# A change to a kernel

A Trainium2 kernel in raw Bass. Each change is traced through the code before it is run; then its result is given, and at the end why.

## The inputs

From the reference program:

~~~python
D_MODEL = 1024
BATCH = 1
SEQ = 256
DEPTH = 1
GRID_W = 64
CTX_LEN = 256
HEAD_DIM = 64
ROPE_THETA = 10000.0
NORM_EPS = 1e-6
Q_BLOCK = 128
DIFF_HEADS = 4
DIFF_V_DIM = 2 * HEAD_DIM
DIFF_WIDTH = DIFF_HEADS * DIFF_V_DIM
GQA_Q_HEADS = 8
GQA_KV_HEADS = 2
GQA_GROUP = GQA_Q_HEADS // GQA_KV_HEADS
GQA_WIDTH = GQA_Q_HEADS * HEAD_DIM
MIX_WIDTH = DIFF_WIDTH + GQA_WIDTH
GQA_KV_WIDTH = GQA_KV_HEADS * HEAD_DIM
IN_COLS = 3 * DIFF_WIDTH + GQA_WIDTH + 2 * GQA_KV_WIDTH
_IN_SPLITS = (DIFF_WIDTH, 2 * DIFF_WIDTH, 3 * DIFF_WIDTH,
              3 * DIFF_WIDTH + GQA_WIDTH, 3 * DIFF_WIDTH + GQA_WIDTH + GQA_KV_WIDTH)
PEER_HEADS = 8
PEER_N_KEYS = 128
PEER_N_EXPERTS = PEER_N_KEYS * PEER_N_KEYS
PEER_QUERY_DIM = 256
PEER_HALF = PEER_QUERY_DIM // 2
PEER_TOPK = 16
PEER_CHUNK = 128
DEPTH_2 = 2
MIX_WIDTH_2 = D_MODEL
FOURIER_WIDTH = MIX_WIDTH_2 // 2
N_HEADS = (MIX_WIDTH_2 - FOURIER_WIDTH) // HEAD_DIM
N_KV_HEADS = 2
KV_GROUP = N_HEADS // N_KV_HEADS
BLOCK = 128
def setup_inputs(seed=0):
    out = dict(first_inputs(seed))
    for name, value in second_inputs(seed + 1).items():
        if name != "x":
            out[name + "_2"] = value
    return out
def setup_inputs(seed=0):
    import zlib
    import numpy as np
    out = dict(_drawn_inputs(seed))
    spreads = {}
    factors = {'norm1_g': 8.0,
     'norm2_g': 8.0,
     'diff_lq1': 8.0,
     'diff_lq2': 3.224,
     'diff_subln_g': 7.713,
     'gqa_q_norm_g': 8.0,
     'gqa_k_norm_g': 8.0,
     'peer_wq': 3.511,
     'peer_subkeys': 3.488,
     'peer_u': 3.946,
     'peer_v': 3.521,
     'norm1_2': 3.694,
     'b_fourier_2': 3.774,
     'q_norm_2': 8.0,
     'k_norm_2': 8.0,
     'sink_2': 8.0,
     'g_fourier_out_2': 6.167,
     'g_attn_out_2': 5.327,
     'norm2_2': 5.524,
     'conv_b_2': 5.462}
    for name, (base, spread) in spreads.items():
        noise = np.random.default_rng([zlib.crc32(name.encode()), seed]).standard_normal(out[name].shape)
        drawn = base * np.exp(spread * noise) if base else spread * noise
        out[name] = __import__('jax').numpy.asarray(drawn.astype(out[name].dtype))
    for name, factor in factors.items():
        out[name] = (out[name] * factor).astype(out[name].dtype)
    return out
~~~

## The kernel

This version passes the check below. Parts that the changes do not touch are left out, as marked.

~~~python
from contextlib import ExitStack
import numpy as np
import concourse.bass as bass
from concourse import mybir
F32 = mybir.dt.float32
F32R = mybir.dt.float32r
U32 = mybir.dt.uint32
ALU = mybir.AluOpType
ACT = mybir.ActivationFunctionType
AX = mybir.AxisListType
P = 128
D = 1024
S = 256
NC = S // P
KD = D // P
# ... lines 16 to 33 left out
MOD_A = 4
# ... lines 35 to 42 left out
IN_PIECES = (4, 2, 4, 4, 4)
# ... lines 44 to 82 left out
    out, at = {}, 0
# ... lines 84 to 92 left out
TB = 4
IN_CHUNKS = ((0, 1, 2, 3), (0, 1, 2, 3), (2, 3), (2, 3), (0, 1, 2, 3))
# ... lines 95 to 106 left out
    def run(self, ins, settle=False):
        ins.then_inc(self.sem, 1)
        self.n += 1
        self.eng.wait_ge(self.sem, self.base + self.n)
        if settle:
            self.eng.sem_inc(self.passed, 1)
# ... lines 113 to 118 left out
def program(nc, x, ctx, const, lpar, b1w, wq, sk, uv, lw, out):
    with ExitStack() as stack:
        def sb(name, shape, dt=F32):
# ... lines 122 to 125 left out
        with nc.sbuf_tensor("arena", [P, 82 * 256], F32) as arena, nc.sbuf_tensor("hT", [P, KD, S], F32) as hT, \
# ... lines 127 to 133 left out
        xr = sb("xr", [P, NC, D])
# ... lines 135 to 141 left out
        wk = sb("wk", [P, 2 * P])
        fg2 = sb("fg2", [P, D])
        rot = sb("rot", [P, 4, NC * HD])
        ps = stack.enter_context(nc.psum_tensor("ps", [P, 8, 512], F32))
# ... lines 146 to 159 left out
        ident = con("ident")
# ... lines 161 to 167 left out
        xn1 = area(8, 4, D)
        hH1 = area(24, KD, 512, of=arena_r)
# ... lines 170 to 235 left out
        junk_v = area(32, D)
        sqx = area(32, NC, D)
        junk = area(28, D)
        silu = small(8, 2)
        sil2 = small(8, 4)
        modc = small(48, 2)
        scA = small(8, 2)
        sc2 = small(8)
        ss = small(32)
# ... lines 245 to 269 left out
        hot = area(76, 512)
        repl = area(78, 256)
        cand = area(79, 256)
        zero = wk[:, 0:P]
        ones = wk[:, P:2 * P]
        rope_t = [area(26, 512), area(28, 512)]
        rope_t2 = [area(53, 512), area(55, 512)]
        const_in, const2_in, x_in, ctx_in, lpar_in, sk_in, wq_in = (sem(n) for n in (
            "const_in", "const2_in", "x_in", "ctx_in", "lpar_in", "sk_in", "wq_in"))
        slot_in = [sem(f"slot_in{i}") for i in range(RING)]
        act_step, dve_step, passed, pool_passed = sem("act_step"), sem("dve_step"), sem("passed"), sem("pool_passed")
        fills = sem("fills")
        silu_exp, silu_ready = sem("silu_exp"), sem("silu_ready")
        mod_used, modrow_out, modcol_done, mod_out, modA_ready = (sem(n) for n in (
            "mod_used", "modrow_out", "modcol_done", "mod_out", "modA_ready"))
        sq_done, var_ready, root_done = sem("sq_done"), sem("var_ready"), sem("root_done")
        rows_ready = sem("rows_ready")
        tile_done, tile_act, tile_dve = sem("tile_done"), sem("tile_act"), sem("tile_dve")
        sil4_ready, mod_sum = sem("sil4_ready"), sem("mod_sum")
        a_raw, a_hi, a_lo, a_used = sem("a_raw"), sem("a_hi"), sem("a_lo"), sem("a_used")
        n1_done, n1_hi, n1_lo = sem("n1_done"), sem("n1_hi"), sem("n1_lo")
        in_hi, in_lo, in_used = sem("in_hi"), sem("in_lo"), sem("in_used")
        proj_act, proj_dve = sem("proj_act"), sem("proj_dve")
# ... lines 293 to 333 left out
        def tile_free(pe, g, off=0):
            if g >= TB:
                prev = g - TB
                pe.wait_ge(tile_act if prev % 2 == 0 else tile_dve, off + prev // 2 + 1)
        def transposes(pe, g0, tiles, off=0, base=0):
            for i, blocks in enumerate(tiles):
                g = g0 + i
                tile_free(pe, g, off)
                for j, b in enumerate(blocks):
                    last = nc.tensor.transpose(ps[:, base + g % TB, j * P:(j + 1) * P], b, ident)
                last.then_inc(tile_done, 1)
        def leave(eng, ops, g0, parity, off=0, base=0):
            for i, parts in enumerate(ops):
                g = g0 + i
                if g % 2 != parity:
                    continue
                eng.wait_ge(tile_done, 2 * off + g + 1)
                for dst, lo, hi, scale, bias in parts:
                    src = ps[:, base + g % TB, lo:hi]
                    if parity == 0:
                        if bias is not None:
                            last = nc.scalar.activation(dst, src, ACT.Identity, bias=bias, scale=scale)
                        elif scale is not None:
                            last = nc.scalar.activation(dst, src, ACT.Copy, scale=scale)
                        else:
                            last = nc.scalar.activation(dst, src, ACT.Copy)
                    elif bias is not None:
                        last = nc.vector.tensor_scalar(dst, src, scale, bias, ALU.mult, ALU.add)
                    elif scale is not None:
                        last = nc.vector.tensor_scalar(dst, src, scale, None, ALU.mult)
# ... lines 364 to 369 stand in the diff
            return modrow[0:4, i % 2, :]
        def first_raw(p):
            return ring[:, p // 2, (2 + p % 2) * PIECE:(3 + p % 2) * PIECE]
        def first_high(act, *pieces):
            for p in pieces:
                if p % 2 == 0:
                    wait_slot(act, p // 2)
                if p >= PIECES:
                    act.wait_ge(a_used, p - PIECES + 1)
                nc.scalar.activation(wHa[p % PIECES], first_raw(p), ACT.Copy).then_inc(a_hi, 1)
        def first_rest(dve, *pieces):
            for p in pieces:
                dve.wait_ge(a_hi, p + 1)
                nc.vector.tensor_tensor(wLa[p % PIECES], first_raw(p), wHa[p % PIECES].bitcast(F32), ALU.subtract)\
                    .then_inc(a_lo, 1)
        def in_buffers(p):
            return (wH0, wL0) if p < PIECES else (wH1, wL1)
        def mod_part(dve, *parts):
            for p in parts:
                i, k = p // KD, p % KD
                acc, weight = macc[:, i % 2, :], slot(MODB_SLOT[i])[:, k, :]
                if k == 0:
                    wait_slot(dve, MODB_SLOT[i])
                    dve.wait_ge(modcol_done, max(MOD_A, MOD_A + i - 1))
# ... lines 394 to 400 left out
        IN_AT = [(b, q) for b, n in enumerate(IN_PIECES) for q in range(n)]
        def in_raw(p):
            b, q = IN_AT[p]
            return ring[:, IN_SLOT[b] % RING, q * PIECE:(q + 1) * PIECE]
        def in_high(act, *pieces):
            for p in pieces:
                b, q = IN_AT[p]
                if q == 0:
                    wait_slot(act, IN_SLOT[b])
                if p >= PIECES:
                    act.wait_ge(in_used, p - PIECES + 1)
                nc.scalar.activation(in_buffers(p)[0][p % PIECES], in_raw(p), ACT.Copy).then_inc(in_hi, 1)
        def in_rest(dve, *pieces):
            for p in pieces:
                dve.wait_ge(in_hi, p + 1)
                high, low = in_buffers(p)
                nc.vector.tensor_tensor(low[p % PIECES], in_raw(p), high[p % PIECES].bitcast(F32), ALU.subtract)\
                    .then_inc(in_lo, 1)
        def ops_qk():
            return ([[(kT[:, k, :], 0, 512, None, None)] for k in range(5)]
                    + [[(qT[:, k, :], i * S, i * S + S, None, None) for i, k in enumerate(pair)] for pair in QPAIRS])
# ... lines 422 to 435 left out
        def buffers_free(act, l, p):
            if p >= 2 + PIECES:
                act.wait_ge(piece_used, l * PL + p - PIECES + 1)
            elif l == 0 and p < 2:
                act.wait_ge(pair_free, NS + TOPK * (STAGES - 1) + 12)
            elif l == 0:
                act.wait_ge(l_half, 2)
            elif p < 2:
# ... lines 444 to 446 left out
        def weight_high(act, l, *pieces):
            for p in pieces:
# ... lines 449 to 451 left out
                elif q == 0 or l == 0 and p == 2:
                    wait_lslot(act, l, j)
                buffers_free(act, l, p)
                if P_O <= p < P_UP:
                    for kk in range(2):
                        cols_, k = slice(kk * 512, (kk + 1) * 512), 2 * q + kk
                        last = nc.scalar.activation(high_of(l, p)[:, cols_], piece_raw(p)[:, cols_], ACT.Copy,
                                                    scale=lpv(l, "gmix")[:, k:k + 1])
                    last.then_inc(w_hi, 1)
                    continue
                nc.scalar.activation(high_of(l, p), piece_raw(p), ACT.Copy).then_inc(w_hi, 1)
        def weight_rest(dve, l, *pieces):
            for p in pieces:
                dve.wait_ge(w_hi, l * PL + p + 1)
                if P_O <= p < P_UP:
# ... lines 467 to 473 left out
                    continue
# ... lines 475 to 478 left out
        def tiles_high(act, l, g0, dst, gain, tiles=range(KD)):
            for k in tiles:
                act.wait_ge(stile_done, l * S_TILES + g0 + k + 1)
                nc.scalar.activation(dst[:, k, :], stile(g0, k), ACT.Copy, scale=gain[:, k:k + 1]).then_inc(hi_out, 1)
# ... lines 483 to 542 left out
        def _(sp):
            head = CO["lam"][0]
            sp.dma_start(cst[:, 0:head], const[:, 0:head]).then_inc(const_in, 16)
            def b1_used(n):
# ... lines 547 to 549 left out
                elif n in IN_SLOT:
# ... lines 551 to 553 left out
            def l_used(l, j):
                if j == 3:
                    sp.wait_ge(yt_done, l * 2 + 2)
                elif j == 4:
# ... lines 558 to 564 left out
            for n in range(B1_SLOTS):
# ... lines 566 to 569 left out
                if n == 1:
                    sp.dma_start(ctxr, ctx.rearrange("(c p) d -> p c d", p=P)).then_inc(ctx_in, 16)
                    sp.dma_start(xr[:, :, :], x.rearrange("(c p) d -> p c d", p=P)).then_inc(x_in, 16)
# ... lines 573 to 576 left out
            sp.wait_ge(modcol_done, MOD_A + MOD_B)
            sp.dma_start(wqb[:, :, :], wq[0, :, :].rearrange("p (k n) -> p k n", k=KD)).then_inc(wq_in, 16)
            sp.wait_ge(in_used, IP)
# ... lines 580 to 600 left out
            for i in range(4):
                c, part = i % 2, slice((i // 2) * 512, (i // 2 + 1) * 512)
                sp.wait_ge(dn_out, 4 * LAYERS - 3 + i)
                sp.dma_start(out[c * P:(c + 1) * P, part], xr[:, c, part]).then_inc(out_done, 16)
            sp.wait_ge(out_done, 64)
        @block.gpsimd
        def _(pool):
            nc.gpsimd.memset(sil2[:, :, 2:4], 0.0).then_inc(fills, 1)
            nc.gpsimd.memset(zero, 0.0).then_inc(fills, 1)
            nc.gpsimd.memset(ones, 1.0).then_inc(fills, 1)
# ... lines 611 to 615 left out
            def stage(n, c):
                pool.wait_ge(ids_ready, n + 1)
                pool.sem_inc(pool_passed, 1)
                for k, at in enumerate(FIRST_SLOTS):
# ... lines 620 to 623 left out
            for k, at in enumerate(FIRST_SLOTS):
# ... lines 625 to 628 left out
                elif at == 4:
                    pool.wait_ge(mod_used, 1)
                elif at == 6:
                    pool.wait_ge(mod_used, MOD_C)
                elif at == 13:
# ... lines 634 to 636 left out
            with pool.Fori(1, PH - 1) as i:
                stage(i * 2, 0)
                stage(i * 2 + 1, 1)
            stage(STAGES - 2, 0)
            pool.wait_ge(ids_ready, STAGES)
            pool.sem_inc(pool_passed, 1)
            for k in range(TOPK):
                pool.wait_ge(pair_free, TOPK * (STAGES - 1) + FIRST_SLOTS.index(k) + 1)
# ... lines 645 to 651 stand in the diff
                for k in range(KD):
# ... lines 653 to 662 stand in the diff
                pe.wait_ge(mod_sum, KD * (i + 1))
                if i < 2:
                    nc.tensor.matmul(ps[:, bank, :], ones, macc[:, i % 2, :], start=True, stop=True).then_inc(modcol_done, 1)
                    return
                for jj in range(4):
# ... lines 668 to 679 stand in the diff
                        k, cols_ = 4 + 2 * (p % 2) + kk, slice(kk * 512, (kk + 1) * 512)
                        nc.tensor.matmul(ps[0:4, bank, :], sil4[:, k, :], wHa[p % PIECES][:, cols_],
                                         start=False, stop=False, skip_group_check=True)
                        last = nc.tensor.matmul(ps[0:4, bank, :], sil4[:, k, :], wLa[p % PIECES][:, cols_],
                                                start=False, stop=(k == KD - 1), skip_group_check=True)
# ... lines 685 to 728 stand in the diff
                        high, low = whole_high[p % PIECES][:, cols_], whole_low[p % PIECES][:, cols_]
                        rows_high = hH1[:, k, j * P:(j + 1) * P]
                        nc.tensor.matmul(dst, rows_high, high, start=(k == 0), stop=False, skip_group_check=True)
# ... lines 732 to 740 stand in the diff
            pe.wait_ge(mod_out, MOD_A + 1)
            transposes(pe, T_QK, [[krow[:, j, k * P:(k + 1) * P] for j in range(4)] for k in range(5)]
                       + [[qrow[:, j, k * P:(k + 1) * P] for k in pair for j in range(NC)] for pair in QPAIRS], base=TURN_BANK)
            pe.wait_ge(tile_act, T_BASE // 2)
            pe.wait_ge(tile_dve, T_BASE // 2)
            def scores(m):
                c, t = units()[m]
# ... lines 748 to 754 left out
            def turn(m):
# ... lines 756 to 759 left out
                for s in range(1 if t < DIFF else 2):
                    src = Pd[:, m % 2, :] if t < DIFF else E[:, m % 2, s, :]
                    for kc in range(4):
                        last = nc.tensor.transpose(ps[:, 4 + s, kc * P:(kc + 1) * P], src[:, kc * P:(kc + 1) * P], ident)
# ... lines 764 to 782 left out
            def turned(c, blocks, bank):
                for k in blocks:
                    last = nc.tensor.transpose(ps[:, bank, (k % 4) * P:(k % 4 + 1) * P], orow[:, c, k * P:(k + 1) * P], ident)
# ... lines 786 to 795 left out
            pe.wait_ge(sil4_ready, 2)
            pe.wait_ge(proj_act, 10)
            scores(0)
            pe.wait_ge(proj_act, 12)
            scores(1)
            for m in range(16):
# ... lines 802 to 806 left out
                if m in MODB_UNIT:
                    i = MODB_UNIT.index(m) + 1
                    pe.wait_ge(mod_out, MOD_A + i)
                    mod_total(i, MODB_BANK[i - 1])
                if m == 10:
                    pe.wait_ge(pv_out, 8)
                    pe.wait_ge(mod_out, MOD_A + 5)
                    turned(0, range(4, KD), 7)
                elif m == 11:
                    pe.wait_ge(rows_ready, 2)
                    pe.wait_ge(o_out, 1)
                    turned(0, range(4), 7)
                elif m == 12:
                    pe.wait_ge(o_out, 2)
                    out_sums(0, 7, 0, 1)
                elif m == 13:
                    out_sums(0, 7, 2, 3)
                    pe.wait_ge(mod_out, MOD_A + MOD_B)
                    out_sums(1, 5, 0, 1)
                elif m == 14:
                    out_sums(1, 5, 2, 3)
                    out_sums(0, 7, 4, 5)
                elif m == 15:
# ... lines 830 to 836 left out
            def norm2_tiles(c, banks):
                pe.wait_ge(rows_ready, 3 + 2 * c)
                for k in range(KD):
                    last = nc.tensor.transpose(ps[:, banks[k // 4], (k % 4) * P:(k % 4 + 1) * P],
                                               xn2[c][:, k * P:(k + 1) * P], ident)
# ... lines 842 to 858 left out
            def back_to_rows(c, banks):
                for half, bank in enumerate(banks):
# ... lines 861 to 877 left out
            pe.wait_ge(rows_ready, 4)
# ... lines 879 to 931 left out
            pe.wait_ge(mod_out, MOD_A + MOD_B + 1)
# ... lines 933 to 949 left out
            for l in range(LAYERS):
# ... lines 951 to 1068 left out
                def turned(m):
# ... lines 1070 to 1072 left out
                    for g in range(2):
                        for kc in range(NC):
                            at = (2 * g + kc) * P
                            last = nc.tensor.transpose(ps[:, 6 + m % 2, at:at + P], E2[:, m % 2, at:at + P], ident)
                    last.then_inc(l_pt, 1)
                def mix_tiles(i):
# ... lines 1079 to 1086 left out
                    for k in range(4):
                        at = half * 512 + k * P
                        last = nc.tensor.transpose(ps[:, bank, k * P:(k + 1) * P], mixr[:, c, at:at + P], ident)
                    last.then_inc(mix_tile, 1)
                def mix_products(i, chunks=range(NC)):
                    half, n, q = i // 4, (i // 2) % 2, i % 2
                    bank = MIX_BANK[half][n]
                    products(P_O + i, [
                        (ps[:, bank + c, :], mixH[:, 4 * half + 2 * q + kk, c * P:(c + 1) * P],
                         mixL[:, 4 * half + 2 * q + kk, c * P:(c + 1) * P], slice(kk * 512, (kk + 1) * 512),
                         q + kk == 0, q + kk == 2) for c in chunks for kk in range(2)], chunks[-1] == NC - 1)
                lscores(0)
                lscores(1)
                for m in range(8):
# ... lines 1101 to 1104 left out
                    elif m == 3:
                        mix_tiles(0)
                    elif m == 4:
# ... lines 1108 to 1150 left out
                def down(k, halves, close=True):
                    pe.wait_ge(act_ready, l * FT + k + 1)
                    return products(P_DOWN + k, [
                        (ps[:, 4 + 2 * n + c, :], actH[:, k, c * P:(c + 1) * P], actL[:, k, c * P:(c + 1) * P],
                         slice(n * 512, (n + 1) * 512), k == 0, k == FT - 1) for c in range(NC) for n in halves], close)
# ... lines 1156 to 1163 left out
        def _(act):
            chain = Chain(act, act_step, passed)
            act.wait_ge(const_in, 16)
            nc.scalar.activation(silu, con("c2").rearrange("p (k v) -> p k v", v=2), ACT.Exp, scale=-1.0)\
                .then_inc(silu_exp, 1)
            def table(func):
                chain.run(nc.scalar.activation(unused, con("ident")[:, 0:1], func))
            def squares(rows, acc, j0, n=NC, waste=junk):
                for j in range(n):
                    ins = nc.scalar.activation(waste, rows[:, j, :], ACT.Square, accum_out=acc[:, j0 + j:j0 + j + 1])
                    chain.run(ins)
            def roots(n, call):
                act.wait_ge(var_ready, call)
                nc.scalar.activation(root[:, 0:n], inv[:, 0:n], ACT.Sqrt).then_inc(root_done, 1)
            def mod_row_out(i, bank):
                if i < MOD_A:
                    act.wait_ge(a_used, 2 * (i + 1))
                else:
                    act.wait_ge(mod_used, i + 1 - MOD_A - MOD_B)
                if i >= MOD_A + MOD_B:
                    act.wait_ge(modcol_done, i)
# ... lines 1185 to 1216 stand in the diff
                if b == 0:
                    nc.scalar.activation(krow[:, j, 0:512], src, ACT.Copy).then_inc(proj_act, 1)
                elif b == 1:
                    nc.scalar.activation(gkraw[:, j, :], src[:, 0:128], ACT.Copy)
                    nc.scalar.activation(vrow[:, j, 512:640], src[:, 128:256], ACT.Copy).then_inc(proj_act, 1)
                elif b == 2:
                    nc.scalar.activation(gqraw[:, j - 2, :], src, ACT.Copy).then_inc(proj_act, 1)
                else:
                    nc.scalar.activation(vrow[:, j, 0:512], src, ACT.Copy).then_inc(proj_act, 1)
            for j in range(2):
                rows_out(0, j)
            in_high(act, 7, 8)
            act.wait_ge(in_used, in_end(1))
            for j in range(4):
                rows_out(1, j)
            in_high(act, 9, 10, 11)
            act.wait_ge(in_used, in_end(2))
            for j in (2, 3):
                rows_out(2, j)
            act.wait_ge(proj_act, 8)
            nc.scalar.activation(sqk, gkraw, ACT.Square)
            nc.scalar.activation(sqq, gqraw, ACT.Square).then_inc(sq_done, 1)
            in_high(act, 12)
            roots(24, 2)
            in_high(act, 13, 14, 15, 16, 17)
            act.wait_ge(lam_sum, 1)
            nc.scalar.activation(lam[:, 0:2], lam[:, 2:4], ACT.Exp).then_inc(lam_exp, 1)
            act.wait_ge(in_used, IP)
# ... lines 1245 to 1248 left out
            def heads_in(call, blocks, bank, gain=1.0):
                act.wait_ge(o_tile, call)
                nc.scalar.activation(oT[:, blocks[0]:blocks[-1] + 1, :], ps[:, bank, :].rearrange("p (k n) -> p k n", n=P),
                                     ACT.Copy, scale=gain).then_inc(o_out, 1)
            for m, (c, t) in enumerate(units()):
# ... lines 1254 to 1256 left out
                for s in range(2):
                    nc.scalar.activation(E[:, m % 2, s, :], ps[:, 2 * (m % 2) + s, :], ACT.Exp,
                                         bias=nmx[:, m % 2, s:s + 1], scale=HD ** -0.5,
                                         accum_out=zs[:, m % 2, s:s + 1]).then_inc(exp_done, 1)
# ... lines 1261 to 1268 left out
                elif m == 10:
                    roots(4, 3)
                elif m == 11:
                    heads_in(1, range(4, KD), 7)
                elif m == 12:
                    heads_in(2, range(4), 7, con("subg"))
            table(ACT.Sqrt)
# ... lines 1276 to 1282 left out
            def norm2_in(c):
                act.wait_ge(n2_done, 2 * c + 1)
                for k in range(4):
                    nc.scalar.activation(hT[:, k, c * P:(c + 1) * P], ps[:, 0, k * P:(k + 1) * P], ACT.Identity,
                                         bias=modc[:, 24 + k, 0:1], scale=sc2[:, k:k + 1]).then_inc(n2_act, 1)
            def rows_in(c, banks):
                for half, bank in enumerate(banks):
# ... lines 1290 to 1296 left out
            def softmax(n, c):
                act.wait_ge(best_ready, n + 1)
                nc.scalar.activation(prob[:, c, :], best[:, c, :], ACT.Exp, bias=pz[:, c, 0:1],
                                     accum_out=pz[:, c, 1:2]).then_inc(prob_done, 1)
# ... lines 1301 to 1307 left out
            table(ACT.Sqrt)
            roots(1, 6)
            table(ACT.Gelu)
            mod_row_out(MOD_A + MOD_B, 6)
# ... lines 1312 to 1319 left out
            def experts(n, c, ends=ENDS, groups=range(GROUPS)):
                for g in groups:
# ... lines 1322 to 1326 left out
                    for k in range(start, end):
                        act.wait_ge(pair_free, TOPK * n + k - 3 + NS)
                        nc.scalar.activation(diag[:, k % 4, :], ident, ACT.Copy, scale=wts[:, c, k:k + 1])\
# ... lines 1330 to 1332 left out
            table(ACT.Gelu)
            mod_row_out(MOD_A + MOD_B + 1, 6)
# ... lines 1335 to 1355 left out
            for l in range(LAYERS):
# ... lines 1357 to 1371 left out
                for b in range(3):
                    if b == 1:
                        weight_high(act, l, 5, 6, 7)
                    for c in range(NC):
# ... lines 1376 to 1380 left out
                        if b == 0:
                            nc.scalar.activation(qraw2[:, c, :], src, ACT.Copy, scale=rs1[:, c:c + 1]).then_inc(lproj_out, 1)
# ... lines 1383 to 1386 left out
                        else:
                            nc.scalar.activation(urow[:, c, :], src, ACT.Copy, scale=rs1[:, c:c + 1]).then_inc(lproj_out, 1)
# ... lines 1389 to 1395 left out
                def mix_square(c, half):
                    return nc.scalar.activation(junk_l, mixr[:, c, half * 512:(half + 1) * 512], ACT.Square,
                                                accum_out=ss[:, 2 * c + half:2 * c + half + 1])
                def waves_out(f):
# ... lines 1400 to 1404 left out
                    else:
                        nc.scalar.activation(yT[:, 2, P:S], src[:, 0, P:0:-1], ACT.Copy, scale=con("fsym")[:, 2:3])
                        last = nc.scalar.activation(yT[:, 3, P:S], src[:, 1, P:0:-1], ACT.Copy, scale=-1.0)
# ... lines 1408 to 1413 left out
                for m in range(8):
# ... lines 1415 to 1417 left out
                    for g in range(2):
                        nc.scalar.activation(E2[:, m % 2, g * S:(g + 1) * S], S2[:, m % 2, g * S:(g + 1) * S], ACT.Exp,
                                             bias=nmx[:, m % 2, g:g + 1], accum_out=zs[:, m % 2, g:g + 1])
# ... lines 1421 to 1444 left out
                table(ACT.Sqrt)
# ... lines 1446 to 1448 left out
                squares(xr, ss, 0, 1)
                act.sem_inc(sq_done, 1)
                roots(2, l * 4 + 10)
                table(ACT.Silu)
# ... lines 1453 to 1463 left out
                for ft in range(FT):
                    for t in range(2):
# ... lines 1466 to 1469 left out
                        nc.scalar.activation(conv[:, ft % 2, t, :], ps[:, 2 * (ft % 2) + t, 0:S], ACT.Identity,
                                             bias=cv[:, ft, 4 * t + 3:4 * t + 4], scale=cv[:, ft, 4 * t + 1:4 * t + 2])\
# ... lines 1472 to 1481 left out
                if l + 1 < LAYERS:
                    weight_high(act, l + 1, 0, 1)
                    table(ACT.Sqrt)
        @block.vector
        def _(dve):
# ... lines 1487 to 1489 left out
            def variance(n, width):
                run(V.tensor_scalar(mean[:, 0:n], ss[:, 0:n], 1.0 / width, EPS, ALU.mult, ALU.add))
# ... lines 1492 to 1521 left out
            dve.wait_ge(const_in, 16)
            run(V.tensor_scalar(silu, silu, 1.0, None, ALU.add))
            run(V.reciprocal(silu, silu))
            V.tensor_tensor(sil2[:, :, 0:2], silu, con("c2").rearrange("p (k v) -> p k v", v=2), ALU.mult)\
                .then_inc(silu_ready, 1)
            dve.wait_ge(silu_ready, 1)
            V.tensor_copy(sil4[:, :, 0:2], sil2[:, :, 0:2]).then_inc(sil4_ready, 1)
# ... lines 1529 to 1534 stand in the diff
            for j in range(4):
                src = ctxr[:, j, :] if j < 2 else xr[:, j - 2, :]
# ... lines 1537 to 1543 stand in the diff
                    half = g1b[:, (i - MOD_A) * 512:(i - MOD_A + 1) * 512]
# ... lines 1545 to 1555 stand in the diff
                run(V.tensor_scalar(scA[:, at, :], modc[:, 8 + 4 * half:12 + 4 * half, :], 1.0, None, ALU.add))
# ... lines 1557 to 1579 stand in the diff
            run(V.tensor_tensor(hot[:, 0:128].rearrange("p (a b) -> p a b", a=2), lq[:, 0:2, :], lq[:, 2:4, :], ALU.mult))
            V.reduce_sum(lam[:, 2:4], hot[:, 0:128].rearrange("p (a b) -> p a b", a=2), axis=AX.X).then_inc(lam_sum, 1)
            cos1 = con("cos1").rearrange("p (c d) -> p c d", c=2)
            sin1 = con("sin1").rearrange("p (c d) -> p c d", c=2)
            rt = [xn1[:, 0, 0:512], xn1[:, 0, 512:1024]]
            dve.wait_ge(n1_done, KD)
            def rotated(b, j, count):
                dst = krow[:, j, 0:512] if b == 0 else qrow[:, j - 2, 0:512]
                rotate(dst, ps[:, IN_BANK[b] + j, :], cos1[:, j - 2, :], sin1[:, j - 2, :], 8, 2, rt).then_inc(proj_dve, 1)
                dve.wait_ge(proj_dve, count)
            mod_part(dve, 0, 1, 2, 3)
            dve.wait_ge(in_used, in_end(0))
            rotated(0, 2, 1)
            in_rest(dve, 7)
            mod_part(dve, 4, 5)
            in_rest(dve, 8)
            mod_part(dve, 6, 7)
            rotated(0, 3, 2)
            in_rest(dve, 9, 10)
            mod_part(dve, 8, 9, 10)
            in_rest(dve, 11)
            mod_part(dve, 11, 12)
            heads_norm1(dve, V, run, variance, newton, rotate, cos1, sin1, rt, lambda p: in_rest(dve, p))
            dve.wait_ge(in_used, in_end(3))
            rotated(3, 2, 3)
            rotated(3, 3, 4)
            dve.wait_ge(proj_act, 2)
# ... lines 1607 to 1610 left out
            mod_bias(MOD_A, 4)
# ... lines 1612 to 1637 left out
            def heads_variance(c):
                dve.wait_ge(sq_done, 3 + c)
                run(V.tensor_reduce(ss[:, 0:4], head_sq[c], AX.X, ALU.add))
                variance(4, P)
            def heads_scale(c):
# ... lines 1643 to 1646 left out
                V.tensor_tensor(o3, o3, rstd[:, 0:4].unsqueeze(2).broadcast_to([P, 4, P]), ALU.mult).then_inc(rows_ready, 1)
            part_at = MODB_EARLY
            for m in range(16):
                if m - 1 in MODB_UNIT:
                    i = MODB_UNIT.index(m - 1)
                    mod_bias(MOD_A + i + 1, MODB_BANK[i])
                if m == 11:
                    heads_scale(0)
                elif m == 13:
                    dve.wait_ge(mod_out, MOD_A + MOD_B)
                    run(V.tensor_scalar(sc2, modc[:, 32:40, 0], 1.0, None, ALU.add))
# ... lines 1658 to 1666 left out
            def square_of_chunk1():
                run(V.tensor_tensor_reduce(out=junk_v, in0=xr[:, 1, :], in1=xr[:, 1, :], scale=1.0, scalar=0.0,
                                           op0=ALU.mult, op1=ALU.add, accum_out=ss[:, 1:2]))
            def gated(row, banks, call0):
                for i, (c, n, bank) in enumerate(banks):
                    dst = xr[:, c, n * 512:(n + 1) * 512]
                    t = hot
# ... lines 1674 to 1680 left out
            def norm2_rows(c):
                run(V.tensor_tensor_reduce(out=xn2[c], in0=xr[:, c, :], in1=xr[:, c, :], scale=1.0, scalar=0.0,
                                           op0=ALU.mult, op1=ALU.add, accum_out=ss[:, 0:1]))
                variance(1, D)
                newton(1, 4 + 2 * c)
                V.tensor_scalar(xn2[c], xr[:, c, :], rstd[:, 0:1], None, ALU.mult).then_inc(rows_ready, 1)
            def norm2_out(c, bank):
                dve.wait_ge(n2_done, 2 * c + 2)
                for k in range(4, KD):
                    V.tensor_scalar(hT[:, k, c * P:(c + 1) * P], ps[:, bank, (k - 4) * P:(k - 3) * P], sc2[:, k:k + 1],
                                    modc[:, 24 + k, 0:1], ALU.mult, ALU.add).then_inc(n2_dve, 1)
# ... lines 1692 to 1757 left out
            def dot(n, c, k, at):
                dve.wait_ge(pair_in[at], 16 * n + 16)
                V.tensor_tensor_reduce(out=urows[at], in0=urows[at], in1=hrow[:, c, :], scale=1.0, scalar=0.0,
                                       op0=ALU.mult, op1=ALU.add, accum_out=dots[:, c, k:k + 1]).then_inc(dots_ready, 1)
# ... lines 1762 to 1798 left out
            dve.wait_ge(mod_out, MODS)
# ... lines 1800 to 2018 left out
def table(n, d, theta, split):
    half = d // 2
    if split:
        freq = (np.float32(theta) ** (-np.arange(half, dtype=np.float32) / np.float32(half))).astype(np.float32)
        row, col = np.arange(n) // 64, np.arange(n) % 64
        ang = [row[:, None].astype(np.float32) * freq, col[:, None].astype(np.float32) * freq]
    else:
        freq = (np.float32(1) / np.float32(theta) ** (np.arange(0, d, 2, dtype=np.float32) / np.float32(d))).astype(np.float32)
        ang = [np.arange(n, dtype=np.float32)[:, None] * freq]
    cos = np.concatenate([np.concatenate([np.cos(a), np.cos(a)], 1) for a in ang], 1)
    sin = np.concatenate([np.concatenate([-np.sin(a), np.sin(a)], 1) for a in ang], 1)
    return cos.astype(np.float32), sin.astype(np.float32)
# ... lines 2031 to 2034 left out
def kernel(**inp):
# ... lines 2036 to 2038 left out
    def chunks(m):
# ... lines 2040 to 2050 left out
        shape = m.shape
# ... lines 2052 to 2061 left out
    const = dict(
        ident=np.eye(P, dtype=np.float32),
# ... lines 2064 to 2093 left out
        half = FW // 2
# ... lines 2095 to 2121 left out
~~~

## The check

Each version is built for the chip and then run in the instruction-level simulator with its race detector on. The run must end, and the outputs must be finite and agree with the reference within bounds. A version can fail by a data race, a semaphore race, a deadlock, NaN or inf, wrong values, a read of memory that it has not written, or a refusal by the build. The simulator fills memory that was never written with NaN and refuses most reads of bytes that still belong to an earlier tile.

## Change 1, to the kernel above

~~~diff
--- before.py
+++ after.py
@@ -364,6 +364,8 @@
                     else:
                         last = nc.vector.tensor_copy(dst, src)
                 last.then_inc(tile_act if parity == 0 else tile_dve, 1)
+        def n1_tile(k):
+            return ps[:, k % 3, :]
         def mod_row(i):
             if i >= MOD_A + MOD_B:
                 return modrow_c[0:2, :]
@@ -645,7 +647,9 @@
                 gather(STAGES - 1, 1, k, k)
         @block.tensor
         def _(pe):
-            pe.wait_ge(const_in, 16)
+            def running(bank, n):
+                for i in range(n):
+                    nc.tensor.matmul(ps[:, bank, 0:256], zero, wk[:, :], start=True, stop=True)
             def mod_rows(i, bank):
                 n = i + IN1 + OUT1
                 wait_slot(pe, n)
@@ -653,10 +657,10 @@
                     last = nc.tensor.matmul(ps[0:2, bank, :], sil2[:, k, 0:2], slot(n)[:, k, :],
                                             start=(k == 0), stop=(k == KD - 1))
                 last.then_inc(mod_used, 1)
-            def mod_cols(i, bank):
+            def mod_cols(i, bank, at=0):
                 pe.wait_ge(modrow_out, i + 1 if i < MOD_A else i + 1 - MOD_B)
                 for jj in range(4):
-                    last = nc.tensor.matmul(ps[:, bank, 2 * jj:2 * jj + 2], mod_row(i)[:, jj * P:(jj + 1) * P],
+                    last = nc.tensor.matmul(ps[:, bank, at + 2 * jj:at + 2 * jj + 2], mod_row(i)[:, jj * P:(jj + 1) * P],
                                             con("sum4")[0:4, :] if i < MOD_A else ident[0:2, 0:2], start=True, stop=True)
                 last.then_inc(modcol_done, 1)
             def mod_total(i, bank):
@@ -668,12 +672,13 @@
                     last = nc.tensor.matmul(ps[:, bank, 2 * jj:2 * jj + 2], macc[:, i % 2, jj * P:(jj + 1) * P],
                                             ones[:, 0:2], start=True, stop=True)
                 last.then_inc(modcol_done, 1)
-            def mod_first(i, bank):
+            def mod_raw(i, bank):
                 wait_slot(pe, i)
                 for k in range(4):
                     last = nc.tensor.matmul(ps[0:4, bank, :], sil2[:, k, :], slot(i)[:, k, :], start=(k == 0),
                                             stop=False, skip_group_check=True)
                 last.then_inc(a_raw, 1)
+            def mod_parts(i, bank):
                 for p in (2 * i, 2 * i + 1):
                     pe.wait_ge(a_lo, p + 1)
                     for kk in range(2):
@@ -685,44 +690,18 @@
                     last.then_inc(a_used, 1)
             def norm1_tiles(*tiles):
                 for k in tiles:
-                    if k >= TB:
-                        pe.wait_ge(n1_lo, k - TB + 1)
+                    if k >= 3:
+                        pe.wait_ge(n1_lo, k - 2)
                     for c in range(4):
-                        last = nc.tensor.transpose(ps[:, k % TB, c * P:(c + 1) * P], xn1[:, c, k * P:(k + 1) * P], ident)
+                        last = nc.tensor.transpose(n1_tile(k)[:, c * P:(c + 1) * P], xn1[:, c, k * P:(k + 1) * P], ident)
                     last.then_inc(n1_done, 1)
-            pe.wait_ge(fills, 1)
-            pe.wait_ge(silu_ready, 1)
-            pe.wait_ge(sil4_ready, 2)
-            for i in range(MOD_A):
-                if i >= 2:
-                    pe.wait_ge(modrow_out, i - 1)
-                if i == MOD_A - 1:
-                    pe.wait_ge(rows_ready, 1)
-                    norm1_tiles(*range(TB))
-                mod_first(i, 4 + i % 2)
-                if i >= 1:
-                    if i >= 3:
-                        pe.wait_ge(mod_out, i - 2)
-                    mod_cols(i - 1, 6 + (i - 1) % 2)
-            pe.wait_ge(mod_out, MOD_A - 2)
-            mod_cols(MOD_A - 1, 6 + (MOD_A - 1) % 2)
-            pe.wait_ge(mod_out, MOD_A)
-            for p, (b, q) in enumerate(IN_AT):
-                if b == 0:
-                    pe.wait_ge(n1_lo, 2 * q + 2)
-                    if q < 2:
-                        norm1_tiles(TB + 2 * q, TB + 2 * q + 1)
-                elif q == 0 and b == 2:
-                    pe.wait_ge(proj_act, 2)
-                elif q == 0 and b == 3:
-                    pe.wait_ge(proj_dve, 2)
-                elif q == 0 and b == 4:
-                    pe.wait_ge(proj_act, 6)
+            def projected(p, chunks, close=True):
+                b, q = IN_AT[p]
                 pe.wait_ge(in_lo, p + 1)
                 w = 256 if b == 1 else 512
                 kp = PIECE // w
                 whole_high, whole_low = in_buffers(p)
-                for j in IN_CHUNKS[b]:
+                for j in chunks:
                     dst = ps[:, IN_BANK[b] + j, 0:w]
                     for kk in range(kp):
                         k, cols_ = q * kp + kk, slice(kk * w, (kk + 1) * w)
@@ -732,9 +711,49 @@
                         nc.tensor.matmul(dst, rows_high, low, start=False, stop=False, skip_group_check=True)
                         last = nc.tensor.matmul(dst, hL1(k)[:, j * P:(j + 1) * P], high, start=False,
                                                 stop=(k == KD - 1), skip_group_check=True)
-                last.then_inc(in_used, 1)
+                if close:
+                    last.then_inc(in_used, 1)
+            pe.wait_ge(fills, 3)
+            running(3, 8)
+            pe.wait_ge(const_in, 16)
+            pe.wait_ge(silu_ready, 1)
+            pe.wait_ge(sil4_ready, 2)
+            for i in range(2):
+                mod_raw(i, 4 + i)
+                mod_parts(i, 4 + i)
+            mod_cols(0, 6)
+            mod_cols(1, 7)
+            mod_raw(2, 4)
+            pe.wait_ge(rows_ready, 1)
+            norm1_tiles(0, 1, 2)
+            mod_parts(2, 4)
+            mod_raw(3, 5)
+            norm1_tiles(3)
+            mod_cols(2, 3)
+            mod_parts(3, 5)
+            pe.wait_ge(mod_out, 2)
+            pe.wait_ge(n1_lo, 2)
+            projected(0, (2, 3), False)
+            mod_cols(3, 3, 8)
+            projected(0, (0, 1))
+            norm1_tiles(4, 5)
+            pe.wait_ge(n1_lo, 4)
+            projected(1, IN_CHUNKS[0])
+            norm1_tiles(6, 7)
+            pe.wait_ge(mod_out, MOD_A)
+            for p, (b, q) in enumerate(IN_AT):
+                if p < 2:
+                    continue
+                if b == 0:
+                    pe.wait_ge(n1_lo, 2 * q + 2)
+                elif q == 0 and b == 2:
+                    pe.wait_ge(proj_act, 2)
+                elif q == 0 and b == 3:
+                    pe.wait_ge(proj_dve, 2)
+                elif q == 0 and b == 4:
+                    pe.wait_ge(proj_act, 6)
+                projected(p, IN_CHUNKS[b])
                 if b == 4 and q == 1:
-                    pe.wait_ge(fills, 3)
                     pe.wait_ge(proj_act, 8)
                     mod_total(0, 4)
             pe.wait_ge(qk_ready, 1)
@@ -1185,32 +1204,43 @@
                 elif i >= 2:
                     act.wait_ge(modcol_done, i - 1)
                 nc.scalar.activation(mod_row(i), ps[0:4 if i < MOD_A else 2, bank, :], ACT.Copy).then_inc(modrow_out, 1)
-            first_high(act, 0, 1, 2, 3)
+            table(ACT.Sqrt)
+            first_high(act, 0, 1, 2)
+            mod_row_out(0, 4)
+            first_high(act, 3)
             act.wait_ge(ctx_in, 16)
             squares(ctxr, ss, 0)
-            act.wait_ge(x_in, 16)
-            squares(xr, ss, 2)
             act.sem_inc(sq_done, 1)
+            mod_row_out(1, 5)
             roots(4, 1)
-            mod_row_out(0, 4)
-            mod_row_out(1, 5)
-            first_high(act, 4, 5, 6, 7)
-            mod_row_out(2, 4)
-            act.wait_ge(modA_ready, 1)
-            for k in range(KD):
-                if k == 2:
-                    act.wait_ge(a_used, 6)
-                if k == 4:
-                    mod_row_out(3, 5)
-                    act.wait_ge(modA_ready, 2)
-                if k % 2 == 0:
-                    in_high(act, k // 2)
+            def rows_high(k):
                 act.wait_ge(n1_done, k + 1)
                 for v in range(2):
                     half = slice((1 - v) * S, (2 - v) * S)
-                    last = nc.scalar.activation(hH1[:, k, half], ps[:, k % TB, half], ACT.Identity,
+                    last = nc.scalar.activation(hH1[:, k, half], n1_tile(k)[:, half], ACT.Identity,
                                                 bias=modc[:, k, v:v + 1], scale=scA[:, k, v:v + 1])
                 last.then_inc(n1_hi, 1)
+            first_high(act, 4, 5)
+            act.wait_ge(modA_ready, 1)
+            act.wait_ge(a_used, 4)
+            rows_high(0)
+            first_high(act, 6)
+            act.wait_ge(a_used, 6)
+            rows_high(1)
+            first_high(act, 7)
+            mod_row_out(2, 4)
+            rows_high(2)
+            in_high(act, 0)
+            rows_high(3)
+            in_high(act, 1)
+            mod_row_out(3, 5)
+            act.wait_ge(modA_ready, 2)
+            rows_high(4)
+            in_high(act, 2)
+            rows_high(5)
+            in_high(act, 3)
+            rows_high(6)
+            rows_high(7)
             in_high(act, 4, 5, 6)
             def rows_out(b, j):
                 src = ps[:, IN_BANK[b] + j, :]
@@ -1529,6 +1559,10 @@
             dve.wait_ge(sil4_ready, 1)
             V.tensor_tensor(sil4[:, :, 2:4], sil2[:, :, 0:2], sil4[:, :, 0:2].bitcast(F32), ALU.subtract).then_inc(sil4_ready, 1)
             first_rest(dve, 0, 1, 2, 3)
+            dve.wait_ge(x_in, 16)
+            for c in range(NC):
+                run(V.tensor_tensor_reduce(out=junk, in0=xr[:, c, :], in1=xr[:, c, :], scale=1.0, scalar=0.0,
+                                           op0=ALU.mult, op1=ALU.add, accum_out=ss[:, 2 + c:3 + c]))
             dve.wait_ge(sq_done, 1)
             variance(4, D)
             newton(4, 1)
@@ -1537,7 +1571,7 @@
                 last = V.tensor_scalar(xn1[:, j, :], src, rstd[:, j:j + 1], None, ALU.mult)
             last.then_inc(rows_ready, 1)
             bm = con("bmod").unsqueeze(2).broadcast_to([P, 48, 2])
-            def mod_bias(i, bank):
+            def mod_bias(i, bank, col=0):
                 dve.wait_ge(modcol_done, i + 1)
                 if MOD_A <= i < MOD_A + 2:
                     dve.wait_ge(g1_in, 16)
@@ -1545,11 +1579,8 @@
                     V.tensor_tensor(half, ps[:, bank, :], half, ALU.add).then_inc(mod_out, 1)
                     return
                 at = 4 * MODA_ORDER[i] if i < MOD_A else 4 * i
-                V.tensor_tensor(modc[:, at:at + 4, :], ps[:, bank, 0:8].rearrange("p (j v) -> p j v", v=2),
+                V.tensor_tensor(modc[:, at:at + 4, :], ps[:, bank, col:col + 8].rearrange("p (j v) -> p j v", v=2),
                                 bm[:, at:at + 4, :], ALU.add).then_inc(mod_out, 1)
-            first_rest(dve, 4, 5)
-            mod_bias(0, 6)
-            first_rest(dve, 6, 7)
             def first_gains(half):
                 at = slice(4 * half, 4 * half + 4)
                 dve.wait_ge(mod_out, 2 * half + 2)
@@ -1557,23 +1588,34 @@
                 V.tensor_tensor(scA[:, at, :], scA[:, at, :], con("n1g")[:, at].unsqueeze(2).broadcast_to([P, 4, 2]),
                                 ALU.mult).then_inc(modA_ready, 1)
                 dve.wait_ge(modA_ready, half + 1)
-            mod_bias(1, 7)
-            first_gains(0)
-            for k in range(KD):
-                if k == 4:
-                    mod_bias(2, 6)
-                    mod_bias(3, 7)
-                    first_gains(1)
-                if k % 2 == 0:
-                    in_rest(dve, k // 2)
+            def rows_rest(k):
                 dve.wait_ge(n1_hi, k + 1)
                 for v in range(2):
                     half = slice((1 - v) * S, (2 - v) * S)
-                    last = V.tensor_scalar(hot[:, half], ps[:, k % TB, half], scA[:, k, v:v + 1], modc[:, k, v:v + 1],
+                    last = V.tensor_scalar(hot[:, half], n1_tile(k)[:, half], scA[:, k, v:v + 1], modc[:, k, v:v + 1],
                                            ALU.mult, ALU.add)
                 run(last)
                 V.tensor_tensor(hL1(k), hot, hH1[:, k, :].bitcast(F32), ALU.subtract).then_inc(n1_lo, 1)
                 dve.wait_ge(n1_lo, k + 1)
+            mod_bias(0, 6)
+            mod_bias(1, 7)
+            first_gains(0)
+            first_rest(dve, 4, 5)
+            rows_rest(0)
+            first_rest(dve, 6)
+            rows_rest(1)
+            first_rest(dve, 7)
+            in_rest(dve, 0)
+            rows_rest(2)
+            rows_rest(3)
+            in_rest(dve, 1)
+            mod_bias(2, 3)
+            mod_bias(3, 3, 8)
+            first_gains(1)
+            for k in range(4, KD):
+                rows_rest(k)
+                if k < 6:
+                    in_rest(dve, k - 2)
             in_rest(dve, 4, 5, 6)
             dve.wait_ge(const2_in, 16)
             lq = con("lam").rearrange("p (a b) -> p a b", a=4)
~~~

### Trace

1. The hunks in order:
- `n1_tile(k)` names bank `k % 3` for norm1 tiles.
- PE drops its opening `const_in` wait and gains `running(bank, n)`, matmuls of `zero` by `wk` into columns 0:256.
- `mod_cols` gains the column offset `at`.
- `mod_first` splits into `mod_raw` and `mod_parts`.
- `norm1_tiles` uses three banks and waits on `n1_lo`.
- The projection body becomes `projected(p, chunks, close)`, and the PE order is rewritten. `mod_cols(2, 3)` and `mod_cols(3, 3, 8)` now share bank 3.
- ACT: an added `table(ACT.Sqrt)`, squares of `ctxr` only, the `x_in` wait removed, and an unrolled `rows_high`.
- DVE: a wait on `x_in`, squares of both chunks of `xr` written to `junk` with sums in `ss[:, 2:4]`, a column argument for `mod_bias`, and an unrolled `rows_rest`.

2. `running(3, 8)`. Are its operands written first? It follows `pe.wait_ge(fills, 3)`, and the three fills are `sil2`, `zero` and `ones`, each adding 1. The value 3 requires all of them. `zero` and `ones` cover `wk[:, 0:256]`, so the matmul reads only written bytes. The output is 256 fp32 columns of one bank. `const_in` is then awaited before `ident` is used. The removed later `fills` wait is subsumed by this one.

3. Modulation pieces 0 to 3. PE runs `mod_raw(0, 4)`, and `mod_parts(0, 4)` needs `a_lo` 2. ACT has done `first_high(act, 0, 1, 2)` and DVE follows. PE brings `a_used` to 2, ACT's `mod_row_out(0, 4)` passes, and `first_high(act, 3)` brings `a_hi` to 4. DVE then reaches `a_lo` 4, so `mod_parts(1, 5)` finishes with `a_used` 4. No cycle here, and bank 4 is reused by `mod_raw(2, 4)` only after `mod_cols(1, 7)` has waited for `modrow_out` 2.

4. The moved squares. ACT's helper is `def squares(rows, acc, j0, n=NC, waste=junk)`, and its call is `squares(ctxr, ss, 0)`, so both ctx chunks write their elementwise squares to `junk = area(28, D)`. The new DVE code has `V.tensor_tensor_reduce(out=junk, in0=xr[:, c, :], ...)`. Is this the same `junk`? The name is bound once in the printed program scope. DVE's own scratch elsewhere is `junk_v = area(32, D)`, a different area. So both engines write the same 1024 fp32 per partition.

5. Does anything order those writers? Before its first square DVE waits for `a_hi` 4, through `first_rest(dve, 0, 1, 2, 3)`, and for `x_in` 16.
- `a_hi` 4 comes from ACT's `first_high(act, 3)`, the activation before the ctx squares, so it does not cover them.
- `x_in` comes from SP's DMA. SP issues it after the ctx DMA, but neither DMA's completion orders an ACT instruction.
- ACT's squares wait for `ctx_in` and for their own chain, not for DVE.
- `dve.wait_ge(sq_done, 1)`, which would cover the ACT squares, stands after the DVE squares.
- ACT next waits on DVE in `roots(4, 1)`, after its squares.

No edge exists either way. Engines run independently, and the Trainium skill's architecture page calls unsynchronised concurrent access to the same memory a real hazard. This is a write-write race on SBUF.

6. Are the sums damaged as well? ACT accumulates into `ss[:, 0:2]` and DVE into `ss[:, 2:4]`, disjoint columns. Nobody reads the junk values, so numbers should survive; the unordered writes remain an error under a race detector. `hH1 = area(24, KD, 512)` spans units 24 to 39 and contains `junk`. ACT's `rows_high(0)` follows `roots`, whose `var_ready` comes after the DVE squares, so that overlap is ordered.

7. Bank 3 next. `norm1_tiles` now touches banks 0 to 2 only. `mod_cols(2, 3)` writes columns 0:8 and gives `modcol_done` 3. DVE reads them in `mod_bias(2, 3)` after `in_rest(dve, 1)`. PE's `mod_cols(3, 3, 8)` writes columns 8:16 after `pe.wait_ge(modrow_out, 4)`. Could that write coincide with the read? ACT reaches `mod_row_out(3, 5)` after `in_high(act, 1)` and waits for `a_used` 8 and `modcol_done` 2; neither mentions `mod_out` 3. PE's other waits, `a_lo` 7 and 8, `mod_out` 2, `n1_lo` 2 and `in_lo` 1, also precede the DVE read. Nothing orders the read and the write. The bytes differ, but the Trainium skill's PSUM page has a TensorE write beside a VectorE read of one bank and quadrant raise `PSUM_COLLISION`, even at disjoint columns. This is a second unordered pair.

8. Deadlock through the middle. Tile 3 waits `n1_lo` 1, which DVE supplies after `rows_rest(0)`; that needs `n1_hi` 1, hence `modA_ready` 1 and `a_used` 4, both reachable. `mod_parts(2, 4)` needs `a_lo` 6, supplied before `rows_rest(0)`. ACT's `a_used` 6 before `rows_high(1)` then follows. `a_lo` 7 comes before `rows_rest(1)`, `a_lo` 8 after it, and `n1_hi` 2 needs nothing from PE beyond tile 1. `mod_parts(3, 5)` closes with `a_used` 8.

9. Later trips. `projected(0, (2, 3), False)` needs `in_lo` 1, ready after `in_high(act, 0)`. Tile 4 waits `n1_lo` 2, tile 5 waits 3, tile 6 waits 4 and tile 7 waits 5. `n1_lo` 5 needs `modA_ready` 2, hence `mod_out` 4; `mod_cols(3, 3, 8)` was issued earlier, so it arrives. `in_used` is incremented once for p = 0, by the closing call. No hang is found. The definitions of `hL1` and `IN_BANK` are left out, so their overlaps are not settled.

10. Weighing: the shared `junk` comes first in time and lacks an ordering edge on every schedule. The bank 3 pair follows and is of the same class. Builder legality shows no problem, and the wait graph reaches the end of this phase. The forecast is a data race, reported first on `junk` between ACT's ctx squares and DVE's x squares.

Verdict before the run: it fails with a data race (chance of passing: 4 in 100).

### Result

The version failed with a data race.

~~~text
RaceCondition: Single-core race (core 0)
WRITE(arena) without proper synchronization with prior op WRITE(arena) which is Activation instruction #9, but this WRITE is only synchronized with Activation instructions through #7.
Prior Instruction I-6403 : ACT Activation wait:S[act_step]>=2 out=[dt.float32@arena_set+7168:[[20992, 128], [1, 1024]], dt.float32@sm_set+169:[[512, 128], [1, 1]]] in=[dt.float32@skb_set+1024:[[2048, 128], [1, 1024]], 0, 1, 0] func=ActivationFunctionType.Square  update:S[act_step]++1
Current Instruction I-8360 : DVE TENSOR_TENSOR_REDUCE wait:S[x_in]>=16 out=[dt.float32@arena_set+7168:[[20992, 128], [1, 1024]], dt.float32@sm_set+170:[[512, 128], [1, 1]]] in=[dt.float32@xr_set:[[2048, 128], [1, 1024]], dt.float32@xr_set:[[2048, 128], [1, 1024]], 0, 1] isa_opcode=174 verify=True op_name=TENSOR_TENSOR_REDUCE rd1_en=True subdim=0 shape=CustomDveShape.TTSS imm2=0.0 row=1 perf_max=0 stateful=False 
~~~

## Trying a fix

Steps 4 and 5 found this: DVE I-8360 writes `junk`, arena offset 7168 (28 × 256), while ACT I-6403, #9, is covered only through #7. `xn1` rows, DVE's own next destination, supply private scratch. Step 7's bank 3 pair needs `mod_out` 3 before `mod_cols(3, 3, 8)`.

~~~diff
--- before.py
+++ after.py
@@ -735,4 +735,5 @@
             pe.wait_ge(n1_lo, 2)
             projected(0, (2, 3), False)
+            pe.wait_ge(mod_out, 3)
             mod_cols(3, 3, 8)
             projected(0, (0, 1))
@@ -1562,5 +1563,5 @@
             dve.wait_ge(x_in, 16)
             for c in range(NC):
-                run(V.tensor_tensor_reduce(out=junk, in0=xr[:, c, :], in1=xr[:, c, :], scale=1.0, scalar=0.0,
+                run(V.tensor_tensor_reduce(out=xn1[:, c, :], in0=xr[:, c, :], in1=xr[:, c, :], scale=1.0, scalar=0.0,
                                            op0=ALU.mult, op1=ALU.add, accum_out=ss[:, 2 + c:3 + c]))
             dve.wait_ge(sq_done, 1)
~~~

DVE's squares no longer touch ACT's scratch, and DVE overwrites `xn1` only after its own waits. The new PE wait is reachable: `mod_bias(2, 3)` needs `modcol_done` 3, tile 3 and `in_hi` 2, all supplied without `mod_cols(3, 3, 8)`. The remaining risk is an overlap in left-out areas such as `hL1` or `wHa`, exposed by the earlier rows. The printed waits on `a_used` make that less likely. Chance of passing: 84 in 100.

The patched version passed the check.

The run confirms that no data race is left that the check reports; it does not test either hunk alone, and the patched version was not run on a chip. The patch cures the fault: the two engines now square into different bytes. The added `mod_out` wait gives up the overlap of `mod_cols(3, 3, 8)`, and of PE's work behind it, with DVE's work up to `mod_bias(2, 3)`. Moving `dve.wait_ge(sq_done, 1)` before the x squares would also order `junk`, at the cost of the overlap of the two engines' squares. That the `a_used` waits make an overlap less likely is a guess at left-out areas.

## Why change 1 failed

The deciding rule comes from the message: a write must be synchronised with another engine's prior write of the same bytes, read or not. Before the change ACT made all four squares in one chain, which ordered them.

On a chip this pair should do no harm (not run). The printed code never reads the square values in `junk`, the sums go to different columns of `ss`, and `rows_high` overwrites the area only after `roots(4, 1)`. So for this pair only the checker objects.

The trace in hindsight. Step 5 decided it: it placed `a_hi` 4 before the ctx squares and `sq_done` after the DVE squares. Step 8 is false in "`n1_hi` 2 needs nothing from PE beyond tile 1": ACT waits for `a_used` 6 before `rows_high(1)`, and PE supplies it through `mod_parts(2, 4)`. No deadlock follows, because `a_lo` 6 precedes `rows_rest(0)`. The bank 3 pair of step 7 stands in the code, but the message does not reach it. The patched version lacks it, since `pe.wait_ge(mod_out, 3)` holds PE's write until DVE's read is complete. By the PSUM page that pair could collide on a chip (not run). Step 9 leaves `hL1` and `IN_BANK` open as unprinted.

To carry over. When work moves from one engine to another, check the throwaway output as well as the result: if the old engine still writes the same scratch, find the wait that orders the two writers, and check that it stands before the later of the two writes.
